# A change to a kernel

A Trainium2 kernel in Tile. Each change is traced through the code before it is run; then its result is given, and at the end why.

## The inputs

From the reference program:

~~~python
D_MODEL = 2048
BATCH = 1
SEQ = 256
DEPTH = 1
N_META = 16
CONV_CH = D_MODEL
CONV_WIDTH = 31
GLA_HEADS = 4
GLA_DK = D_MODEL // 2 // GLA_HEADS
GLA_DV = D_MODEL // GLA_HEADS
GLA_GATE_RANK = 16
GLA_TAU = 16.0
GLA_CHUNK = 64
PEER_HEADS = 8
PEER_NKEYS = 128
PEER_N = PEER_NKEYS * PEER_NKEYS
PEER_DK = 256
PEER_TOPK = 16
PEER_TOKEN_BLOCK = 128
EPS = 1e-6
COL_CONV = 2 * CONV_CH
COL_Q = GLA_HEADS * GLA_DK
COL_K = GLA_HEADS * GLA_DK
COL_V = GLA_HEADS * GLA_DV
COL_R = GLA_HEADS * GLA_DV
COL_A = GLA_GATE_RANK
COL_MERGE = 2 * D_MODEL
COL_TOTAL = COL_CONV + COL_Q + COL_K + COL_V + COL_R + COL_A + COL_MERGE
N_MEM = 256
N_MIXERS = 2
EXPAND = 2
INNER = EXPAND * D_MODEL
XA_HEADS = 4
XA_WIDTH = INNER // 4
XA_DIM = XA_WIDTH // XA_HEADS
MIX_WIDTH = INNER - XA_WIDTH
DN_HEAD_DIM = 128
DN_V_HEADS = MIX_WIDTH // DN_HEAD_DIM
DN_QK_HEADS = DN_V_HEADS // 2
DN_QK_WIDTH = DN_QK_HEADS * DN_HEAD_DIM
DN_CONV = 4
DN_CHUNK = 64
SB_HEAD_DIM = 128
SB_BLOCK = 128
def setup_inputs(seed=0):
    out = dict(first_inputs(seed))
    for name, value in second_inputs(seed + 1).items():
        if name != "x":
            out[name + "_2"] = value
    return out
def setup_inputs(seed=0):
    import zlib
    import numpy as np
    out = dict(_drawn_inputs(seed))
    spreads = {}
    factors = {'conv_ln_g': 2.966,
     'conv_ln_b': 3.087,
     'gla_norm_g': 3.449,
     'norm_g_2': 3.802,
     'mem_norm_g_2': 8.0,
     'xa_q_norm_g_2': 8.0,
     'xa_k_norm_g_2': 8.0,
     'dn_out_norm_g_2': 6.136}
    for name, (base, spread) in spreads.items():
        noise = np.random.default_rng([zlib.crc32(name.encode()), seed]).standard_normal(out[name].shape)
        drawn = base * np.exp(spread * noise) if base else spread * noise
        out[name] = __import__('jax').numpy.asarray(drawn.astype(out[name].dtype))
    for name, factor in factors.items():
        out[name] = (out[name] * factor).astype(out[name].dtype)
    return out
~~~

## The kernel

This version passes the check below. Parts that the changes do not touch are left out, as marked.

~~~python
import math
from contextlib import ExitStack
import concourse.bass as bass
import concourse.tile as tile
from concourse import mybir
F32 = mybir.dt.float32
F32R = mybir.dt.float32r
I32 = mybir.dt.int32
U32 = mybir.dt.uint32
BF = mybir.dt.bfloat16
AF = mybir.ActivationFunctionType
OP = mybir.AluOpType
AX = mybir.AxisListType
PSUM = bass.MemoryType.PSUM
D = 2048
KT = D // 128
NT = 256
NM = 16
# ... lines 19 to 25 left out
class Background:
    def __init__(self):
        self.work = []
        self.busy = False
        self.fine = False
    def add(self, gen, rate):
        self.work.append([gen, rate, 0.0])
        return self.work[-1]
    def tick(self, fine=False):
        if self.busy or fine != self.fine:
            return
        self.busy = True
        for w in list(self.work):
            w[2] += w[1] / 16.0 if fine else w[1]
            while w[2] >= 1.0:
                w[2] -= 1.0
                if next(w[0], StopIteration) is StopIteration:
                    self.work.remove(w)
                    break
        self.busy = False
    def drain(self, item=None):
        self.busy = True
        for w in list(self.work):
            if item is None or w is item:
                for _ in w[0]:
                    pass
                self.work.remove(w)
        self.busy = False
def build(tc, I, out):
    nc = tc.nc
    V, S, T, G = nc.vector, nc.scalar, nc.tensor, nc.gpsimd
    ctx = ExitStack()
    with ctx:
        _build(tc, nc, V, S, T, G, ctx, I, out)
def _build(tc, nc, V, S, T, G, ctx, I, out):
    def pool(name, bufs=1, **kw):
        return tc.tile_pool(name=name, bufs=bufs, reuse_waits="tile", **kw)
    cst = ctx.enter_context(pool("cst"))
    hp = ctx.enter_context(pool("hp"))
    st = ctx.enter_context(pool("stream", bufs=2))
    sm = ctx.enter_context(pool("small", bufs=4))
    pxp = ctx.enter_context(ExitStack())
    xp = pxp.enter_context(pool("xp"))
    ps = ctx.enter_context(pool("ps", bufs=2, space=PSUM))
    def acc():
        return ps.tile([128, 512], F32, name="acc", tag="acc", bufs=4)
    def ptp():
        return ps.tile([128, 512], F32, name="tp", tag="tp", bufs=2)
    def pmm():
        return ps.tile([128, 512], F32, name="mm", tag="mm", bufs=2)
    bg = Background()
    HL = 4
# ... lines 78 to 83 stand in the diff
    nc.sync.dma_start(meta, I["meta_tokens"])
    h = hp.tile([128, 2, D], F32, name="h")
    for t in range(2):
        nc.sync.dma_start(h[:, t], I["x"][0, t * 128:(t + 1) * 128, :])
    ident = cst.tile([128, 128], F32, name="ident")
    triu = cst.tile([128, 128], F32, name="triu")
    mneg = cst.tile([128, 128], F32, name="mneg")
    tok = cst.tile([128, 2], F32, name="tok")
    iota_b = cst.tile([128, 16], BF, name="iota_b")
    ones = cst.tile([128, 128], F32, name="ones")
    lev0 = cst.tile([128, 128], F32, name="lev0")
    plv = ctx.enter_context(ExitStack())
# ... lines 96 to 99 left out
    with pool("setup") as su:
        jp = su.tile([128, 128], I32, name="jp")
        G.iota(jp, pattern=[[1, 128]], base=0, channel_multiplier=-1)
        col = su.tile([128, 128], I32, name="col")
        G.iota(col, pattern=[[1, 128]], base=0, channel_multiplier=0)
        row = su.tile([128, 128], I32, name="row")
        G.iota(row, pattern=[[0, 128]], base=0, channel_multiplier=1)
        V.tensor_scalar(ident, jp, 0.0, None, op0=OP.is_equal)
        V.tensor_scalar(triu, jp, 0.0, None, op0=OP.is_ge)
        upper = su.tile([128, 128], F32, name="upper")
        V.tensor_scalar(upper, jp, 0.0, None, op0=OP.is_gt)
        V.tensor_scalar(mneg, triu, 1.0, BIG, op0=OP.subtract, op1=OP.mult)
# ... lines 112 to 116 left out
        V.tensor_tensor(row, row, col, op=OP.bitwise_xor)
# ... lines 118 to 126 left out
        rows = su.tile([5, 128], F32, name="xrows")
# ... lines 128 to 134 left out
        T.transpose(p[:, :5], rows, ident[:5, :5])
        V.tensor_copy(xag, p[:, :5])
        V.tensor_scalar(xag[:, 0:2], xag[:, 0:2], 1.0 / 16.0, None, op0=OP.mult)
# ... lines 138 to 140 left out
    def split_store(hi, lo, src, scale=None):
        if scale is None:
            S.copy(hi, src)
            V.tensor_sub(lo, src, hi)
        else:
            S.activation(hi, src, AF.Copy, scale=scale)
# ... lines 147 to 160 stand in the diff
        lo = st.tile([128] + shape, F32R, name="lo", tag="lo", bufs=HL)
        return hi, lo
    def stream(src, nk, n, tick=True):
        raw = load(src, [nk, n])
        if tick:
            bg.tick()
        for f in range(2):
            hi, lo = split_tiles([nk // 2, n])
            split_store(hi, lo, raw[:, f * (nk // 2):(f + 1) * (nk // 2)])
            yield f * (nk // 2), hi, lo
    def mm3(o, lh, ll, rh, rl, start, stop):
        T.matmul(o, lhsT=lh, rhs=rh, start=start, stop=False)
        T.matmul(o, lhsT=lh, rhs=rl, start=False, stop=False)
        T.matmul(o, lhsT=ll, rhs=rh, start=False, stop=stop)
        if o.shape[-1] > 256:
            bg.tick(True)
        bg.tick(True)
# ... lines 178 to 185 stand in the diff
                    for kk in range(4):
                        k = kg * 8 + k0 + kk
# ... lines 188 to 197 stand in the diff
                    for kk in range(2):
                        k = kg * 4 + k0 + kk
                        mm3(a[t], xh[:, k, ts], xl[:, k, ts], hi[:, kk], lo[:, kk], k == 0, k == nk - 1)
        return a
    def rsqrt(v, shape, wk=None):
        r = (wk or sm).tile(shape, F32, name="rs_r")
        u = (wk or sm).tile(shape, F32, name="rs_u")
        V.tensor_scalar(u.bitcast(I32), v.bitcast(I32), 1, None, op0=OP.logical_shift_right)
        V.tensor_scalar(r.bitcast(I32), u.bitcast(I32), -1.0, float(0x5F3759DF), op0=OP.mult, op1=OP.add)
        V.tensor_scalar(v, v, -0.5, None, op0=OP.mult)
        for _ in range(3):
            V.tensor_mul(u, r, r)
            V.tensor_mul(u, u, v)
            V.scalar_tensor_tensor(r, u, 1.5, r, op0=OP.add, op1=OP.mult)
        return r
    def rstd_of(ss, n, shape, wk=None):
        v = (wk or sm).tile(shape, F32, name="rs_v")
        V.tensor_scalar(v, ss, 1.0 / n, EPS, op0=OP.mult, op1=OP.add)
        return rsqrt(v, shape, wk)
    def square_sums(srcs, junk):
        ss = sm.tile([128, len(srcs)], F32, name="ssn")
        if any(n < 128 for _, n, _ in srcs):
            V.memset(ss, 1.0)
        for i, (x, n, _) in enumerate(srcs):
            S.activation(junk[:n], x, AF.Square, accum_out=ss[:n, i:i + 1])
# ... lines 223 to 230 stand in the diff
            for t, x in enumerate(srcs):
                S.activation(bv[:, q % 2, t], x[:, q * 512:(q + 1) * 512], AF.Copy, scale=rs[:, t:t + 1])
        scale(0)
        yield
        for k in range(KT):
            if k % 4 == 0 and k < 12:
                scale(k // 4 + 1)
            p = (ptp, pmm)[k % 2]()
            for t in range(2):
                T.transpose(p[:, t * 128:(t + 1) * 128], chunk(bv[:, k // 4 % 2, t], k % 4), ident)
            split_store(xh[:, k], xl[:, k], p[:, :NT], gcol(k))
# ... lines 242 to 246 left out
        for i, (_, n, o) in enumerate(toks):
# ... lines 248 to 253 left out
        a = xp.tile([128, KT, n], F32R, name="xh", tag="xh")
        b = xp.tile([128, KT, n], F32R, name="xl", tag="xl")
        return a, b
    w_in = I["w_in"][0]
    xh, xl = x_tiles(NM + NT)
    toks = [(meta, NM, 0), (h[:, 0], 128, NM), (h[:, 1], 128, NM + 128)]
    rB = along(nw1, rstd_of(square_sums(toks, nw1.tile([128, D], F32, name="junk")), D, [128, 3]), toks)
# ... lines 261 to 268 left out
    table = tc.dram_tile([128 * 128 * NT, 1], F32, name="table")
    zq = iter(range(16))
    def zeros(x):
        z = cst.tile([128, 128], F32, name="zero", tag="zero", bufs=1)
        V.tensor_scalar(z.bitcast(I32), x.bitcast(I32), 0, None, op0=OP.bitwise_and)
        nc.gpsimd.dma_start(table.rearrange("(q p a b) o -> q p a (b o)", q=16, p=128, b=128)[next(zq)],
                            z[:, None, :].to_broadcast([128, 16, 128]))
# ... lines 276 to 289 left out
    def log_decays():
# ... lines 291 to 301 left out
        for l, n, o in zip(la, (NM, 128, 128), (0, NM, NM + 128)):
            for c in range(2):
                cs = slice(c * 512, (c + 1) * 512)
# ... lines 305 to 329 left out
    ca = h.rearrange("p a (b t) -> p (a b) t", t=NT)
# ... lines 331 to 369 left out
    bg.drain()
# ... lines 371 to 374 left out
    def gla_core(hd, kT, qT, vt, vm, rs):
        fd = slice(2 * hd, 2 * hd + 2)
        bb = b[:, fd]
        kk = kT[:, :, NM:]
        att = gp.tile([128, 2, 128], F32, name="att")
        p = pmm()
        for c in range(2):
            cs = slice(c * 128, (c + 1) * 128)
# ... lines 383 to 387 left out
        for lv in range(7):
# ... lines 389 to 393 left out
            E = gw.tile([128, 2, NT], F32, name="E")
            Pv = gw.tile([128, 2, NT], F32, name="P")
            b0, b1 = halves(bb)
            e0, e1 = halves(E)
# ... lines 398 to 406 left out
            for c in range(2):
                cs = slice(c * 128, (c + 1) * 128)
# ... lines 409 to 424 left out
        for dst, n, o in ((kdm, NM, 0), (kd0, 128, NM)):
# ... lines 426 to 436 left out
        for c in range(2):
            cs = slice(c * 128, (c + 1) * 128)
# ... lines 439 to 452 left out
            S.activation(sq.rearrange("p d t -> p (d t)"), po, AF.Square, accum_out=ss)
            r = rstd_of(ss, 512, [128, 1])
            V.scalar_tensor_tensor(rs[:, c], po, r, rs[:, c], op0=OP.mult, op1=OP.mult)
            yield
        for f in range(4):
            p = ptp()
            for c in range(2):
                T.transpose(p[:, c * 128:(c + 1) * 128], rs[:, c, f * 128:(f + 1) * 128], ident)
            k = hd * 4 + f
            S.activation(ot[:, k], p[:, :NT], AF.Copy, scale=pcol(GN, k))
# ... lines 463 to 492 stand in the diff
        qT = gw.tile([128, 2, NT], F32, name="qT")
        for f, a in enumerate(proj_w(w_in, C_Q + hd * 256, xh, xl, NT, NM)):
            S.activation(qT[:, f], a, AF.Copy, scale=1.0 / 16.0)
        rs = gw.tile([128, 2, 512], F32, name="rs")
        for t, a in enumerate(proj_a(w_in, 0, KT, C_R + hd * 512, xh, xl, NM)):
            S.activation(rs[:, t], a, AF.Silu)
        vT = [gp.tile([128, NM + NT], F32, name=f"vT{f}") for f in range(4)]
        for g in range(2):
            for f, a in enumerate(proj_w(w_in, C_V + hd * 512 + g * 256, xh, xl, NM + NT)):
                S.copy(vT[2 * g + f], a)
        if core is not None:
            bg.drain(core)
        vt = gp.tile([128, 2, 512], F32, name="vt")
        vm = gp.tile([NM, 512], F32, name="vm")
        for dst, n, o in ((vm, NM, 0), (vt[:, 0], 128, NM), (vt[:, 1], 128, NM + 128)):
            p = ptp()
            for f in range(4):
                T.transpose(p[:n, f * 128:(f + 1) * 128], vT[f][:, o:o + n], ident)
            S.copy(dst, p[:n])
        core = bg.add(gla_core(hd, kT, qT, vt, vm, rs), 3.5)
    bg.drain()
    pgl.close()
    pmx = ctx.enter_context(ExitStack())
    m = pmx.enter_context(pool("mx")).tile([128, 2, D], F32, name="m")
    pot = ctx.enter_context(ExitStack())
    potp = pot.enter_context(pool("oth"))
    oth = potp.tile([128, KT, NT], F32R, name="oth")
    otl = potp.tile([128, KT, NT], F32R, name="otl")
    for q in range(4):
        fs = slice(q * 4, q * 4 + 4)
        split_store(oth[:, fs], otl[:, fs], ot[:, fs])
    phg.close()
    phg, hgp, hgw = conv_pools()
    hg = hgp.tile([128, 16 - FA, 14 + NM + NT], F32, name="hg")
    V.memset(hg[:, :, :14], 0.0)
    def conv():
        yield from taps(hg, FA, 16 - FA)
        phg.close()
        with pool("ln", side="right") as ln:
            def total(x):
                p = pmm()
                T.matmul(p[:, :NT], lhsT=ones, rhs=x, start=True, stop=True)
                return p[:, :NT]
            s8 = ln.tile([128, 4, NT], F32, name="s8")
            V.tensor_add(s8, ca[:, 0:4], ca[:, 4:8])
            V.tensor_add(s8, s8, ca[:, 8:12])
            yield
            V.tensor_add(s8, s8, ca[:, 12:16])
# ... lines 541 to 543 left out
            V.tensor_scalar(mu, total(s8[:, 0]), 1.0 / D, None, op0=OP.mult)
# ... lines 545 to 574 left out
    for cb in range(4):
        cs = slice(cb * 512, (cb + 1) * 512)
# ... lines 577 to 585 left out
    bg.drain()
    pyc = ctx.enter_context(ExitStack())
    yp = pyc.enter_context(pool("yc"))
    ych = yp.tile([128, KT, NT], F32R, name="ych")
    ycl = yp.tile([128, KT, NT], F32R, name="ycl")
    bg.add(conv_parts(ych, ycl), 1.0)
    pg1 = ctx.enter_context(ExitStack())
    g1 = pg1.enter_context(pool("g1")).tile([128, 2, D], F32, name="g1")
    for cb in range(4):
        for t, a in enumerate(proj_a(w_in, 0, KT, C_G + cb * 512, xh, xl, NM)):
            S.activation(g1[:, t, cb * 512:(cb + 1) * 512], a, AF.Tanh, scale=0.5)
        zeros(g1[:, 0, cb * 512:cb * 512 + 128])
    bg.drain()
# ... lines 599 to 606 stand in the diff
    with pool("ycw", bufs=2) as yw:
        for cb in range(4):
            cs = slice(cb * 512, (cb + 1) * 512)
            for t, a in enumerate(proj_a(I["w_conv_out"][0], 0, KT, cb * 512, ych, ycl)):
                u = yw.tile([128, 512], F32, name="u")
                V.scalar_tensor_tensor(u, g1[:, t, cs], 1.0, a, op0=OP.add, op1=OP.mult)
                V.tensor_add(m[:, t, cs], m[:, t, cs], u)
            zeros(u[:, :128])
            for k in range(cb * 4, cb * 4 + 4):
                p = ptp()
                for t in range(2):
                    T.transpose(p[:, t * 128:(t + 1) * 128], m[:, t, k * 128:(k + 1) * 128], ident)
                split_store(mth[:, k], mtl[:, k], p[:, :NT], half)
    pg1.close()
# ... lines 621 to 639 stand in the diff
    xh, xl = x_tiles()
    ss = n2.tile([128, 2], F32, name="ssq")
    V.tensor_reduce(ss, ss4, axis=AX.X, op=OP.add)
    rB = along(n2, rstd_of(ss, D, [128, 2]), [(h[:, 0], 128, 0), (h[:, 1], 128, 128)])
    for k in range(KT):
        xs = n2.tile([128, NT], F32, name="xs", bufs=2)
        V.tensor_mul(xs, hT[:, k], rB)
        split_store(xh[:, k], xl[:, k], xs, n2g[:, k:k + 1])
    pn2.close()
    pcw.close()
    plv.close()
# ... lines 651 to 686 stand in the diff
    gts = tkp.tile([128, 8, 2, 16], F32, name="gts")
    before = []
    def top16(vals, idx, src, work):
        V.max(vals[:, 0:8], src)
        V.max_index(idx[:, 0:8], vals[:, 0:8], src)
        V.match_replace(work, in_to_replace=vals[:, 0:8], in_values=src, imm_value=-3.0e38)
        V.max(vals[:, 8:16], work)
        V.max_index(idx[:, 8:16], vals[:, 8:16], work)
    def choose_head(hd, sc, ts):
        nt, ns = len(ts), len(ts) * 16
        ti = tkp.tile([128, 2, 2, 16], U32, name="ti")[:, :nt]
# ... lines 698 to 712 left out
            w = tkp.tile([128, 112], F32, name="w2")
# ... lines 714 to 732 left out
        V.tensor_tensor(pa[:, 1], fif, sf[:, 0], op=OP.subtract)
        yield
        sg = tkp.tile([128, 2], F32, name="sg")[:, :nt]
        V.tensor_reduce(sg, ge, axis=AX.X, op=OP.add)
        V.reciprocal(sg, sg)
        V.tensor_tensor(ge, ge, sg[:, :, None].to_broadcast([128, nt, 16]), op=OP.mult)
        eq = tkp.tile([128, 2, 32, 16], BF, name="eq")[:, :, :ns]
        V.tensor_tensor(eq, pa[:, :, :, None].to_broadcast([128, 2, ns, 16]),
                        iota_b[:, None, None, :].to_broadcast([128, 2, ns, 16]), op=OP.is_equal)
        for t in range(nt):
            e4 = eq[:, :, t * 16:(t + 1) * 16]
# ... lines 744 to 750 stand in the diff
        for t in ts:
            for s in range(16):
                d = G.indirect_dma_start(
                    out=table, out_offset=bass.IndirectOffsetOnAxis(ap=idx[:, hd, t, s:s + 1].bitcast(U32), axis=0),
                    in_=gts[:, hd, t, s:s + 1], in_offset=None, compute_op=OP.add)
                for hd0, t0, d0 in before:
                    if hd0 == hd or t0 != t:
                        tc.declare_no_dep(d.ins, d0.ins, reason="other tokens, or other experts of a head")
                before.append((hd, t, d))
# ... lines 760 to 767 left out
    with pool("pq") as pq:
        kT = pq.tile([128, 16, 128], F32, name="pkT")
        raw = st.tile([128, 8, 2, 128], F32, name="raw", tag="raw", bufs=RW)
# ... lines 771 to 773 left out
        for g in range(4):
            p = ptp()
            for j in range(4):
                T.transpose(p[:, j * 128:(j + 1) * 128], rk[:, g * 4 + j], ident)
            S.copy(kT[:, g * 4:g * 4 + 4], p.rearrange("p (j n) -> p j n", j=4))
        for g in range(8):
            qT = pq.tile([128, 2, NT], F32, name="pqT", bufs=2)
            for f, a in enumerate(proj_w(I["peer_wq"][0], g * 256, xh, xl, NT, quads=True)):
                S.copy(qT[:, f], a)
            p = pmm()
            for t in range(2):
                for j in range(2):
                    T.matmul(p[:, (t * 2 + j) * 128:(t * 2 + j + 1) * 128], lhsT=qT[:, j, t * 128:(t + 1) * 128],
                             rhs=kT[:, 2 * g + j], start=True, stop=True)
            sc = tkp.tile([128, 2, 2, 128], F32, name="sc", bufs=8)
            S.copy(sc, p.rearrange("p (t j n) -> p t j n", t=2, j=2))
# ... lines 790 to 818 stand in the diff
        x = xp.tile([128, 2, D], F32, name="memx", tag="xh")
        y = xp.tile([128, D], F32, name="memy", tag="xl")
        for t in range(2):
            nc.gpsimd.dma_start(x[:, t], I["mem_2"][0, t * 128:(t + 1) * 128, :])
        toks = [(x[:, 0], 128, 0), (x[:, 1], 128, 128)]
        ss = square_sums(toks, y)
        yield
# ... lines 826 to 839 stand in the diff
            vm2 = mkp.tile([128, 2, 1024], F32, name="vm2")
            pmt = ctx.enter_context(ExitStack())
            mtp = pmt.enter_context(pool("memt", side="right"))
            nfb = mtp.tile([128, D], F32, name="nfb")
            mh = mtp.tile([128, KT, NT], F32R, name="mh")
# ... lines 845 to 872 stand in the diff
    oxa = xap.tile([128, 2, 1024], F32, name="oxa")
    def heads_norm(wk, a, dst):
        q = wk.tile([128, 512], F32, name="hq", tag="hq")
        S.activation(q, a, AF.Square)
        ss = sm.tile([128, 2], F32, name="ss2")
        V.tensor_reduce(ss, q.rearrange("p (h d) -> p h d", h=2), axis=AX.X, op=OP.add)
        r = rstd_of(ss, 256, [128, 2])
        V.tensor_tensor(dst.rearrange("p (h d) -> p h d", h=2), a.rearrange("p (h d) -> p h d", h=2),
                        r[:, :, None].to_broadcast([128, 2, 256]), op=OP.mult)
    def heads_T(src, dst, f0, g0):
# ... lines 883 to 888 left out
    bg.fine = True
    ctx.enter_context(tc.manual_schedule(engines={mybir.EngineType.PE}))
# ... lines 891 to 893 left out
    xh, xl = x_tiles()
# ... lines 895 to 907 left out
        for _ in range(n):
            yield
        yield from work
    def decays(ds_):
        rws = I["dn_conv_w_2"][0].rearrange("j (f p) -> (j f) p", p=128)
        rows = []
        for n in range(2):
            rows.append(ds_.tile([96, 128], F32, name="drow"))
# ... lines 916 to 921 left out
        wh, wl = split_tiles([KT, 48])
# ... lines 923 to 976 left out
    with ExitStack() as pk:
        kvw = pk.enter_context(pool("kvw", bufs=2, side="right"))
        wkv = I["mem_w_kv_2"][0]
        with pool("norm3") as wk:
# ... lines 981 to 993 left out
            for cb in (0, 1):
                if cb == 1:
                    bg.add(later(5, norm_parts(sq, [h[:, 0], h[:, 1]], r2, lambda k: pcol(NG, k), xh, xl)), 6.0)
                for a in proj_a(wkv, 0, KT, cb * 512, mh, ml):
                    kn = kvw.tile([128, 512], F32, name="kn", bufs=4)
                    heads_norm(kvw, a, kn)
                    ks.append(kn)
            bg.drain()
            for t in range(2):
                V.tensor_scalar(h[:, t], h[:, t], r[:, t:t + 1], None, op0=OP.mult)
        ds_ = pk.enter_context(pool("dset", bufs=2))
        bg.add(decays(ds_), 1.3)
        for cb in (2, 3):
            bg.add(heads_T(ks[(cb - 2) * 2:(cb - 1) * 2], km, (cb - 2) * 4, 2), 1.3)
            for t, a in enumerate(proj_a(wkv, 0, KT, cb * 512, mh, ml)):
                S.copy(vm2[:, t, (cb - 2) * 512:(cb - 1) * 512], a)
        bg.drain()
    pmt.close()
    def attend(wk, cb, qs):
        qm = wk.tile([128, 4, 256], F32, name="qm", bufs=1)
        yield from heads_T(qs, qm, 0, 0)
        es, sums = [], []
        for t in range(2):
            p = pmm()
# ... lines 1018 to 1021 left out
            mx = sm.tile([128, 2], F32, name="mx")
# ... lines 1023 to 1056 left out
    def tmp(shape=(128, 4, 128)):
        return wk2.tile(list(shape), F32, name="w", tag="w")
# ... lines 1059 to 1092 left out
        for dst, c in ((q.rk, 0), (q.rq, 1)):
# ... lines 1094 to 1101 left out
        q.be = gp1.tile([128, 4], F32, name="be")
# ... lines 1103 to 1113 left out
    def delta(g, q, vT):
# ... lines 1115 to 1122 left out
        for t in range(2):
            ts = slice(t * 128, (t + 1) * 128)
# ... lines 1125 to 1133 left out
        for t in range(2):
            ts = slice(t * 128, (t + 1) * 128)
# ... lines 1136 to 1140 left out
            for c in range(2):
                for j in range(2):
                    js = slice(2 * j, 2 * j + 2)
                    dst = n_[:, j].rearrange("p c v -> p v c") if c == 0 else qe[:, js]
# ... lines 1145 to 1168 left out
        def compact(x, lv, h):
            c = tmp((128, 256))
            S.copy(c.rearrange("p (n w) -> p n w", w=2 << lv), part(x, lv, h))
            return c
# ... lines 1173 to 1190 left out
        for lv in range(1, 7):
# ... lines 1192 to 1207 left out
            for t in range(2):
# ... lines 1209 to 1216 left out
                up = part(Tm[t], lv, 0)
# ... lines 1218 to 1268 left out
            ss = gp2.tile([128, 4], F32, name="ss4")
# ... lines 1270 to 1295 left out
        for c, c0 in ((0, 1536), (1, 0)):
# ... lines 1297 to 1302 left out
    def values(g):
        vT = gp1.tile([128, 4, NT], F32, name="vT2", bufs=1)
        for v2 in range(2):
            c0 = 3072 + g * 512 + v2 * 256
# ... lines 1307 to 1312 left out
    def attended(g):
        cs = slice((g - 6) * 512, (g - 5) * 512)
# ... lines 1315 to 1318 left out
    def project_out(g, yh, yl, last=False):
        for cb in range(4):
            cs = slice(cb * 512, (cb + 1) * 512)
# ... lines 1322 to 1329 left out
    def attended_y(g):
        y = y_tiles()
        for _ in put_y([oxa[:, t, (g - 6) * 512:(g - 5) * 512] for t in range(2)], *y, None):
            pass
        return y
    with pool("att", bufs=2) as wk:
        qs = [[wk.tile([128, 512], F32, name=f"qn{cb}{t}", bufs=1) for t in range(2)] for cb in range(2)]
        queries(wk, 0, qs[0])
        queries(wk, 1, qs[1])
        att = bg.add(attend(wk, 0, qs[0]), 3.3)
        kq = keys_queries(0)
        bg.drain(att)
        bg.add(attend(wk, 1, qs[1]), 3.3)
        vT = values(0)
        bg.drain()
    pmk.close()
    gp2 = pd.enter_context(pool("dg", bufs=2))
    wk2 = pd.enter_context(pool("dt", bufs=6))
    for g in range(6):
        q = kq
        main = bg.add(delta(g, q, vT), (3.0, 3.0, 3.0, 3.0, 3.0, 2.35)[g])
        if g == 0:
            attended(6)
        else:
# ... lines 1354 to 1356 left out
            end = bg.add(ending(prev, zs, y), 1.5)
# ... lines 1358 to 1366 left out
        else:
            bg.drain(end)
            project_out(g - 1, *y)
        if g < 5:
            bg.drain()
# ... lines 1372 to 1375 left out
    bg.drain(main)
    bg.add(wrap_up(q, zs), 1.5)
    project_out(7, *y)
    bg.drain()
    y = y_tiles()
    for _ in y_out(q, y):
# ... lines 1382 to 1388 left out
def kernel(**inputs):
    import numpy as _np
    import concourse.bacc as _bacc
    import concourse.tile as _tile
    from concourse import mybir as _mybir
    from concourse.bass_utils import run_bass_kernel_spmd as _run
    nc = _bacc.Bacc("TRN2", target_bir_lowering=False, num_devices=1)
    arrays, args = {}, {}
    for name in _INS:
        a = _np.ascontiguousarray(inputs[name])
        arrays[f"in_{name}_dram"] = a
        args[name] = nc.dram_tensor(f"in_{name}_dram", a.shape, _mybir.dt.from_np(a.dtype), kind="ExternalInput").ap()
    outs = []
    for i, (shape, dtype) in enumerate(_OUTS):
        dt = _mybir.dt.from_np(_np.dtype(dtype))
        outs.append(nc.dram_tensor(f"out_{i}_dram", shape, dt, kind="ExternalOutput").ap())
    with _tile.TileContext(nc, schedule_with_timeline_sim=True) as tc:
        build(tc, args, outs[0])
    r = _run(nc, [arrays], core_ids=[0])
    return r.results[0]["out_0_dram"]
~~~

## The check

Each version is built for the chip and then run in the instruction-level simulator with its race detector on. The run must end, and the outputs must be finite and agree with the reference within bounds. A version can fail by a data race, a semaphore race, a deadlock, NaN or inf, wrong values, a read of memory that it has not written, or a refusal by the build. The simulator fills memory that was never written with NaN and refuses most reads of bytes that still belong to an earlier tile. Tile gives a tile its slot at its first write; tiles of one tag take their slots in the order in which the code first writes them, while other ready work may be reordered; a deadlock over slots is found when the kernel is built. The race detector takes semaphore waits and drains, with what follows from them, as order. Queue order serves between TensorE's matmuls and transposes, except in the row-tile case below; on another engine it does not order a compute instruction's write after an earlier compute instruction's read, whatever the distance. It also counts as data races, when nothing orders them, two engines on one PSUM bank and 32-partition quadrant, reads included; two matmuls from different row tiles of one tiling mode into one bank and quadrant; and two Pool instructions in which different Q7 cores both read or both write the same 16 partitions, the cores being counted from each operand's start partition. A wait on an engine's compute instruction covers its earlier compute instructions. Most reads of SBUF or PSUM bytes last written under another tensor's name are refused, padding included.

## Change 1, to the kernel above

~~~diff
--- before.py
+++ after.py
@@ -78,6 +78,10 @@
     RW = 4
     HB = 10
     CH = 2.5
+    ND = 32
+    NS = 112
+    NR = 128
+    RD = 6
     pn1 = ctx.enter_context(ExitStack())
     nw1 = pn1.enter_context(pool("norm1"))
     meta = nw1.tile([NM, D], F32, name="meta", bufs=1)
@@ -147,14 +151,8 @@
             V.scalar_tensor_tensor(lo, src, scale, hi.bitcast(F32), op0=OP.mult, op1=OP.subtract)
     def load(src, shape):
         raw = st.tile([128] + shape, F32, name="raw", tag="raw", bufs=RW)
-        if isinstance(src, list):
-            for q, x in enumerate(src):
-                nc.sync.dma_start(raw[q * 32:(q + 1) * 32], x)
-        elif len(src.shape) == 4:
-            for g in range(2):
-                nc.sync.dma_start(raw[:, g * 4:g * 4 + 4], src[:, g])
-        else:
-            nc.sync.dma_start(raw, src)
+        for dst, x in src(raw) if callable(src) else [(raw, src)]:
+            nc.sync.dma_start(dst, x)
         return raw
     def split_tiles(shape):
         hi = st.tile([128] + shape, F32R, name="hi", tag="hi", bufs=HL)
@@ -178,8 +176,11 @@
     def proj_w(w, c0, xh, xl, nt, t0=0, quads=False):
         a = [acc() for _ in range(2)]
         for kg in range(2):
-            src = w[kg * 1024:(kg + 1) * 1024, c0:c0 + 256]
-            src = src.rearrange("(g p k) n -> p g k n", g=2, k=4) if quads else src.rearrange("(k p) n -> p k n", p=128)
+            src = w[kg * 1024:(kg + 1) * 1024, c0:c0 + 256].rearrange("(k p) n -> p k n", p=128)
+            if quads:
+                v = w[:, c0:c0 + 256].rearrange("(r j p k) n -> r j p k n", r=4, j=4, k=4)
+                src = lambda raw: [(raw[r * 32:(r + 1) * 32, j * 4:j * 4 + 4], v[r, kg * 2 + j])
+                                   for j in range(2) for r in range(4)]
             for k0, hi, lo in stream(src, 8, 256):
                 for f in range(2):
                     fs = slice(f * 128, (f + 1) * 128)
@@ -188,10 +189,13 @@
                         mm3(a[f][:, :nt], hi[:, kk, fs], lo[:, kk, fs], xh[:, k, t0:t0 + nt], xl[:, k, t0:t0 + nt],
                             k == 0, k == KT - 1)
         return [x[:, :nt] for x in a]
-    def proj_a(w, r0, nk, c0, xh, xl, t0=0):
+    def proj_a(w, r0, nk, c0, xh, xl, t0=0, quad=None):
         a = [acc() for _ in range(2)]
         for kg in range(nk // 4):
             src = w[r0 + kg * 512:r0 + (kg + 1) * 512, c0:c0 + 512].rearrange("(k p) n -> p k n", p=128)
+            if quad is not None:
+                v = w[kg * 512:(kg + 1) * 512].rearrange("(k p) (r j n) -> k j p r n", p=128, r=4, j=4)
+                src = lambda raw: [(raw[:, k].rearrange("p (r n) -> p r n", r=4), v[k, quad]) for k in range(4)]
             for k0, hi, lo in stream(src, 4, 512):
                 for t in range(2):
                     ts = slice(t0 + t * 128, t0 + (t + 1) * 128)
@@ -223,8 +227,6 @@
         return ss
     def chunk(x, k):
         return x[:, k * 128:(k + 1) * 128]
-    def chunk4(x, k):
-        return x.rearrange("p (g c k) -> p g k c", g=4, k=4)[:, k // 4, k % 4]
     def norm_parts(buf, srcs, rs, gcol, xh, xl):
         bv = buf.rearrange("p (b t c) -> p b t c", b=2, t=2)
         def scale(q):
@@ -463,30 +465,38 @@
             yield
     U = I["peer_u"][0]
     CR = 6.3
-    PRE = [1, 3, 4]
+    PRE = [4, 5, 6, 7, 12, 13, 14, 15, 16, 17, 18, 19]
     NU = len(PRE)
     UA = 1
-    utd = tc.dram_tile([NU, 4, 128, 4, 512], F32, name="utd")
-    def u_rows(q, kg):
-        return load([U[q * 512:(q + 1) * 512, kg * 512 + r * 128:kg * 512 + (r + 1) * 128]
-                     .rearrange("(b p) d -> p b d", p=32) for r in range(4)], [16, 128])
-    def turn(dst, raw, kk):
-        V.transpose(dst.rearrange("p (b e) -> p b e", b=16), raw.rearrange("p b (e k) -> p k b e", k=4)[:, kk])
+    utd = tc.dram_tile([NU, 128, KT, 128], F32, name="utd")
+    def fetch(dst, rows, ids):
+        G.indirect_dma_start(out=dst, out_offset=None, in_=rows,
+                             in_offset=bass.IndirectOffsetOnAxis(ap=ids.bitcast(U32), axis=0))
+    def u_rows(e):
+        if e < ND:
+            return load(lambda raw: [(raw[r * 32:(r + 1) * 32], U[e * 128:(e + 1) * 128, r * 512:(r + 1) * 512]
+                                      .rearrange("(b p) d -> p b d", p=32)) for r in range(4)], [4, 512])
+        raw = load(lambda raw: [], [4, 512])
+        for n in range(4):
+            fetch(raw[:, n], U.rearrange("e (r f) -> (e r) f", r=4), ids["u"][:, n, e - ND:e - ND + 1])
+        return raw
+    def turn(dst, raw, j):
+        V.transpose(dst.rearrange("p k (b e) -> p k b e", b=4),
+                    raw.rearrange("p b (j e k) -> p j k b e", j=4, k=4)[:, j])
     def u_ahead(up):
-        for i, q in enumerate(PRE):
-            for kg in range(4):
-                raw = u_rows(q, kg)
-                for k2 in range(2):
-                    tu = up.tile([128, 2, 512], F32, name="tua")
-                    for k in range(2):
-                        turn(tu[:, k], raw, k2 * 2 + k)
-                    nc.gpsimd.dma_start(utd[i, kg, :, k2 * 2:k2 * 2 + 2], tu)
-                    yield
+        for i, e in enumerate(PRE):
+            raw = u_rows(e)
+            for f in range(2):
+                tu = up.tile([128, 8, 128], F32, name="tua")
+                for j in range(2):
+                    turn(tu[:, j * 4:j * 4 + 4], raw, f * 2 + j)
+                nc.gpsimd.dma_start(utd[i, :, f * 8:f * 8 + 8], tu)
+                yield
     upl = pgl.enter_context(pool("ua"))
     core = None
     for hd in range(GH):
         if hd == UA:
-            bg.add(u_ahead(upl), 8 * NU / (12.0 * (4 - UA)) * 1.05)
+            bg.add(u_ahead(upl), 2 * NU / (12.0 * (4 - UA)) * 1.05)
         kT = gw.tile([128, 2, NM + NT], F32, name="kT")
         for f, a in enumerate(proj_w(w_in, C_K + hd * 256, xh, xl, NM + NT)):
             S.copy(kT[:, f], a)
@@ -599,8 +609,9 @@
     pn2 = ctx.enter_context(ExitStack())
     n2 = pn2.enter_context(pool("norm2", side="right"))
     n2g = n2.tile([128, KT], F32, name="n2g")
-    nc.gpsimd.dma_start(n2g.rearrange("p (g k) -> p g k", g=4),
-                        I["norm2_g"][0].rearrange("(g p k) -> p g k", g=4, k=4))
+    for r in range(4):
+        nc.gpsimd.dma_start(n2g[r * 32:(r + 1) * 32].rearrange("p (j k) -> p j k", j=4),
+                            I["norm2_g"][0, r * 512:(r + 1) * 512].rearrange("(j p k) -> p j k", j=4, k=4))
     ss4 = n2.tile([128, 2, 4], F32, name="ss4")
     mth = xp.tile([128, KT, NT], F32R, name="mth", tag="xh")
     mtl = xp.tile([128, KT, NT], F32R, name="mtl", tag="xl")
@@ -621,19 +632,24 @@
     pyc.close()
     hT = pn2.enter_context(pool("hT", side="right")).tile([128, KT, NT], F32, name="hT")
     if True:
-        for cb in range(4):
-            cs = slice(cb * 512, (cb + 1) * 512)
-            for t, a in enumerate(proj_a(I["w_out"][0], 0, KT, cb * 512, mth, mtl)):
-                hc = h[:, t, cs]
-                V.tensor_add(hc, hc, a)
-                S.activation(n2.tile([128, 512], F32, name="junk", bufs=2), hc, AF.Square,
-                             accum_out=ss4[:, t, cb:cb + 1])
-            zeros(h[:, 0, cb * 512:cb * 512 + 128])
-            for k in range(cb * 4, cb * 4 + 4):
+        for j in range(4):
+            hq = []
+            for t, a in enumerate(proj_a(I["w_out"][0], 0, KT, 0, mth, mtl, quad=j)):
+                hc = h[:, t].rearrange("p (r j n) -> p r j n", r=4, j=4)[:, :, j]
+                x = n2.tile([128, 512], F32, name="hq", bufs=3)
+                xr = x.rearrange("p (r n) -> p r n", r=4)
+                V.tensor_tensor(xr, hc, a.rearrange("p (r n) -> p r n", r=4), op=OP.add)
+                S.activation(n2.tile([128, 512], BF, name="junk", bufs=1), x, AF.Square, accum_out=ss4[:, t, j:j + 1])
+                hq.append(x)
+            zeros(hq[0][:, :128])
+            for k in range(4):
                 p = ptp()
                 for t in range(2):
-                    T.transpose(p[:, t * 128:(t + 1) * 128], chunk4(h[:, t], k), ident)
-                S.copy(hT[:, k], p[:, :NT])
+                    T.transpose(p[:, t * 128:(t + 1) * 128], hq[t].rearrange("p (n k) -> p k n", k=4)[:, k], ident)
+                S.copy(hT[:, j * 4 + k], p[:, :NT])
+            for t in range(2):
+                S.copy(h[:, t].rearrange("p (r j n) -> p r j n", r=4, j=4)[:, :, j],
+                       hq[t].rearrange("p (r n) -> p r n", r=4))
     pmx.close()
     pxp.close()
     xp = ctx.enter_context(pool("xq"))
@@ -651,36 +667,41 @@
     NQ = 32
     Vv = I["peer_v"][0]
     pge = ctx.enter_context(ExitStack())
-    gel = pge.enter_context(pool("gel", bufs=HB, side="right"))
+    gel = pge.enter_context(pool("gel", bufs=ND // 2 - 7, side="right"))
     tup = pge.enter_context(pool("tu", bufs=2, side="right"))
+    pg8 = ctx.enter_context(ExitStack())
+    gel8 = pg8.enter_context(pool("gel8", bufs=8, side="right"))
     gels = {}
-    def u_parts(q, kg):
-        if q in PRE:
-            yield from stream(utd[PRE.index(q), kg], 4, 512, False)
+    def u_parts(e):
+        if e in PRE:
+            for k0, hi, lo in stream(utd[PRE.index(e)], KT, 128, False):
+                yield k0, hi, lo
             return
-        raw = u_rows(q, kg)
-        for k2 in range(2):
-            hi, lo = split_tiles([2, 512])
-            tu = tup.tile([128, 2, 512], F32, name="tu")
-            for kk in range(2):
-                turn(tu[:, kk], raw, k2 * 2 + kk)
+        raw = u_rows(e)
+        for f in range(2):
+            hi, lo = split_tiles([8, 128])
+            tu = tup.tile([128, 8, 128], F32, name="tu")
+            for j in range(2):
+                turn(tu[:, j * 4:j * 4 + 4], raw, f * 2 + j)
             split_store(hi, lo, tu)
-            yield k2 * 2, hi, lo
-    def hidden(q):
-        a = [pmm() for _ in range(2)]
-        for kg in range(4):
-            for k0, hi, lo in u_parts(q, kg):
-                for e in range(4):
-                    es = slice(e * 128, (e + 1) * 128)
-                    for kk in range(2):
-                        k = kg * 4 + k0 + kk
-                        mm3(a[e // 2][:, e % 2 * NT:(e % 2 + 1) * NT], hi[:, kk, es], lo[:, kk, es], xh[:, k], xl[:, k],
-                            k == 0 and e % 2 == 0, k == KT - 1 and e % 2 == 1)
-            yield
-        g = gel.tile([128, 4, NT], F32, name="gel")
+            yield f * 8, hi, lo
+    ids = {}
+    def hidden(e2):
+        a = pmm()
         for e in range(2):
-            S.activation(g[:, e * 2:e * 2 + 2], a[e].rearrange("p (e t) -> p e t", e=2), AF.Gelu)
-        gels[q] = g
+            for k0, hi, lo in u_parts(e2 * 2 + e):
+                for kk in range(8):
+                    k = k0 + kk
+                    mm3(a[:, e * NT:(e + 1) * NT], hi[:, kk], lo[:, kk], xh[:, k], xl[:, k],
+                        k == 0 and e == 0, k == KT - 1 and e == 1)
+            if e == 0:
+                yield
+        g = (gel8 if e2 < 8 else gel).tile([128, 2, NT], F32, name="gel")
+        S.activation(g, a.rearrange("p (e t) -> p e t", e=2), AF.Gelu)
+        gels[e2] = g
+        yield
+    pix = ctx.enter_context(ExitStack())
+    ixp = pix.enter_context(pool("ix"))
     ptk = ctx.enter_context(ExitStack())
     tkp = ptk.enter_context(pool("tk"))
     idx = tkp.tile([128, 8, 2, 16], I32, name="idx")
@@ -744,7 +765,7 @@
             V.tensor_tensor(e4, e4, tf[:, t, :, None, :].to_broadcast([128, 2, 16, 16]), op=OP.mult)
         ii = tkp.tile([128, 2, 32], F32, name="ii")[:, :, :ns]
         V.tensor_reduce(ii, eq, axis=AX.X, op=OP.add)
-        V.scalar_tensor_tensor(ii[:, 0], ii[:, 1], 128.0, ii[:, 0], op0=OP.mult, op1=OP.add)
+        V.scalar_tensor_tensor(ii[:, 0], ii[:, 0], 128.0, ii[:, 1], op0=OP.mult, op1=OP.add)
         for t in range(nt):
             V.tensor_scalar(idx[:, hd, ts[t]], ii[:, 0, t * 16:(t + 1) * 16], 256.0, tok[:, ts[t]:ts[t] + 1], op0=OP.mult, op1=OP.add)
         yield
@@ -790,29 +811,117 @@
             scs.append(sc)
             if g == 0:
                 bg.add(choose(), CH)
-    for q in range(HB):
-        for _ in hidden(q):
+    for e2 in range(ND // 2):
+        for _ in hidden(e2):
             bg.tick()
     bg.drain()
     ptk.close()
+    def compact():
+        ev = rdp.tile([128, NR], I32, name="ev", bufs=1)
+        G.iota(ev, pattern=[[128, NR]], base=0, channel_multiplier=1)
+        rev = rdp.tile([128, NR], F32, name="rev", bufs=1)
+        V.tensor_scalar(rev, ev, -1.0, 128.0 * NR, op0=OP.mult, op1=OP.add)
+        used = rdp.tile([128, NR], F32, name="used", bufs=1)
+        cum = rdp.tile([128, NR + 1], F32, name="cum", bufs=1)
+        V.memset(cum[:, ND:ND + 1], float(ND))
+        order = tc.dram_tile([128 * NR, 1], I32, name="order")
+        put = []
+        for c in range(ND, NR, RD):
+            cs = slice(c, c + RD)
+            rd = rdp.tile([128, RD, NT], F32, name="rd")
+            nc.gpsimd.dma_start(rd, table.rearrange("(i p t) o -> p i (t o)", p=128, t=NT)[:, cs])
+            mx = rdp.tile([128, RD], F32, name="mx")
+            V.tensor_reduce(mx, rd, axis=AX.X, op=OP.max)
+            V.tensor_scalar(used[:, cs], mx, 0.0, None, op0=OP.is_gt)
+            for k in range(c, c + RD):
+                V.tensor_add(cum[:, k + 1:k + 2], cum[:, k:k + 1], used[:, k:k + 1])
+            p = pmm()
+            T.matmul(p[:, :RD], lhsT=triu, rhs=used[:, cs], start=True, stop=False)
+            T.matmul(p[:, :RD], lhsT=ones, rhs=cum[:, cs], start=False, stop=True)
+            V.scalar_tensor_tensor(mx, used[:, cs], -1.0, rev[:, cs], op0=OP.add, op1=OP.mult)
+            pos = rdp.tile([128, RD], I32, name="pos")
+            V.scalar_tensor_tensor(pos, p[:, :RD], -1.0, mx, op0=OP.add, op1=OP.subtract)
+            for k in range(RD):
+                d = G.indirect_dma_start(
+                    out=order, out_offset=bass.IndirectOffsetOnAxis(ap=pos[:, k:k + 1].bitcast(U32), axis=0),
+                    in_=ev[:, c + k:c + k + 1], in_offset=None)
+                for d0 in put:
+                    tc.declare_no_dep(d.ins, d0.ins, reason="other places")
+                put.append(d)
+            yield
+        p = pmm()
+        T.matmul(p[:, :1], lhsT=ones, rhs=cum[:, NR:NR + 1], start=True, stop=True)
+        ids["n"] = ixp.tile([128, 1], I32, name="count")
+        V.tensor_copy(ids["n"], p[:, :1])
+        n = NR - ND
+        rows = rdp.tile([n, 128], I32, name="rows", bufs=1)
+        nc.gpsimd.dma_start(rows, order.rearrange("(b p) o -> b (p o)", p=128)[ND:])
+        yield
+        of = rdp.tile([n, 128], F32, name="of", bufs=1)
+        V.tensor_copy(of, rows)
+        oq = rdp.tile([n, 4, 4, 32], F32, name="oq", bufs=1)
+        for r in range(4):
+            V.tensor_scalar(oq[:, :, r], of.rearrange("b (n e) -> b n e", n=4), 4.0, float(r), op0=OP.mult, op1=OP.add)
+        p = ptp()
+        for k in range(4):
+            T.transpose(p[:, k * n:(k + 1) * n], oq[:, k].rearrange("b r e -> b (r e)"), ident[:n, :n])
+        ids["u"] = ixp.tile([128, 4, n], I32, name="iu")
+        V.tensor_copy(ids["u"], p[:, :4 * n].rearrange("p (k b) -> p k b", k=4))
+        p = ptp()
+        T.transpose(p[:, :n], of, ident[:n, :n])
+        ids["g"] = ixp.tile([128, n], I32, name="ig")
+        V.tensor_copy(ids["g"], p[:, :n])
+        ids["v"] = ixp.tile([128, 2, n], I32, name="iv")
+        for k in range(2):
+            V.tensor_scalar(ids["v"][:, k], p[:, :n], 2.0, float(k), op0=OP.mult, op1=OP.add)
+        yield
     pwt = ctx.enter_context(ExitStack())
-    wp = pwt.enter_context(pool("wt", bufs=4))
+    wp = pwt.enter_context(pool("wt", bufs=8))
     pww = pwt.enter_context(ExitStack())
     ww = pww.enter_context(pool("wtw", bufs=2))
-    def weigh(q):
-        wh = wp.tile([128, 4, NT], F32R, name="wh")
-        wl = wp.tile([128, 4, NT], F32R, name="wl")
-        gq = ww.tile([128, 4, NT], F32, name="gq")
-        nc.gpsimd.dma_start(gq, table.rearrange("(p i t) o -> p i (t o)", p=128, t=NT)[:, q * 4:q * 4 + 4])
-        for e2 in range(2):
-            es = slice(e2 * 2, e2 * 2 + 2)
-            wf = ww.tile([128, 2, NT], F32, name="wf", bufs=1)
-            V.tensor_mul(wf, gels[q][:, es], gq[:, es])
-            split_store(wh[:, es], wl[:, es], wf)
+    def weigh(e2, wp, ww):
+        wh = wp.tile([128, 2, NT], F32R, name="wh")
+        wl = wp.tile([128, 2, NT], F32R, name="wl")
+        gq = ww.tile([128, 2, NT], F32, name="gq", bufs=3)
+        if e2 * 2 < ND:
+            nc.gpsimd.dma_start(gq, table.rearrange("(i p t) o -> p i (t o)", p=128, t=NT)[:, e2 * 2:e2 * 2 + 2])
+        else:
+            for e in range(2):
+                k = e2 * 2 + e - ND
+                fetch(gq[:, e], table.rearrange("(e t) o -> e (t o)", t=NT), ids["g"][:, k:k + 1])
+        wf = ww.tile([128, 2, NT], F32, name="wf")
+        V.tensor_mul(wf, gels[e2], gq)
+        split_store(wh, wl, wf)
         return wh, wl
+    def v_parts(e2, hf):
+        if e2 * 2 < ND:
+            return stream(Vv[e2 * 256:(e2 + 1) * 256, hf * 1024:(hf + 1) * 1024].rearrange("(b p) d -> p b d", p=128),
+                          2, 1024)
+        def gather(raw):
+            for e in range(2):
+                k = e2 * 2 + e - ND
+                fetch(raw[:, e], Vv.rearrange("e (h f) -> (e h) f", h=2), ids["v"][:, hf, k:k + 1])
+            return []
+        return stream(gather, 2, 1024)
+    def add_values(e0, ne, hf, cur):
+        a = [[acc() for _ in range(2)] for _ in range(2)]
+        for e2 in range(ne):
+            for e, hi, lo in v_parts(e0 + e2, hf):
+                wh, wl = cur[e2]
+                for t in range(2):
+                    ts = slice(t * 128, (t + 1) * 128)
+                    for c in range(2):
+                        cs = slice(c * 512, (c + 1) * 512)
+                        mm3(a[t][c], wh[:, e, ts], wl[:, e, ts], hi[:, 0, cs], lo[:, 0, cs],
+                            e2 == 0 and e == 0, e2 == ne - 1 and e == 1)
+            yield e2
+        for t in range(2):
+            for c in range(2):
+                cs = slice(hf * 1024 + c * 512, hf * 1024 + (c + 1) * 512)
+                V.tensor_add(h[:, t, cs], h[:, t, cs], a[t][c])
     def all_hidden():
-        for q in range(HB, NQ):
-            yield from hidden(q)
+        for e2 in range(ND // 2, NS // 2):
+            yield from hidden(e2)
     def memory(nfb, mh, ml):
         g = I["normf_g"]
         nc.gpsimd.dma_start(nfb, bass.AP(tensor=g.tensor, offset=g.offset, ap=[[0, 128], [1, D]]))
@@ -826,14 +935,30 @@
         rs = rstd_of(ss, D, [128, 2])
         yield
         yield from norm_parts(y, [x[:, 0], x[:, 1]], rs, lambda k: pcol(MG, k), mh, ml)
-    cur = [weigh(q) for q in range(4)]
-    bg.add(all_hidden(), 1.0)
-    for g in range(NQ // 4):
+    cur = [weigh(e2, wp, ww) for e2 in range(8)]
+    pg8.close()
+    prd = ctx.enter_context(ExitStack())
+    rdp = prd.enter_context(pool("rd", bufs=2, side="right"))
+    bg.add(compact(), 1.0)
+    VG = NS // 16
+    for g in range(VG):
         nxt = []
-        if g == NQ // 4 - 1:
+        if g == VG - 1:
             bg.drain()
             pww.close()
             pge.close()
+            with tc.If(nc.values_load(ids["n"][0:1, 0:1]) > NS * 128):
+                with ExitStack() as more:
+                    gel = more.enter_context(pool("gel2", bufs=2))
+                    tup = more.enter_context(pool("tu2", bufs=2))
+                    w2 = more.enter_context(pool("wt2", bufs=2))
+                    for e2 in range(NS // 2, NR // 2):
+                        for _ in hidden(e2):
+                            pass
+                        c2 = [weigh(e2, w2, w2)]
+                        for hf in range(2):
+                            for _ in add_values(e2, 1, hf, c2):
+                                pass
             pmk = ctx.enter_context(ExitStack())
             mkp = pmk.enter_context(pool("mk", side="right"))
             km = mkp.tile([128, 8, 256], F32, name="km")
@@ -845,28 +970,22 @@
             ml = mtp.tile([128, KT, NT], F32R, name="ml")
             bg.add(memory(nfb, mh, ml), 1.4)
         for hf in range(2):
-            a = [[acc() for _ in range(2)] for _ in range(2)]
-            for e2 in range(8):
-                r0 = (g * 16 + e2 * 2) * 128
-                src = Vv[r0:r0 + 256, hf * 1024:(hf + 1) * 1024].rearrange("(b p) d -> p b d", p=128)
-                for e, hi, lo in stream(src, 2, 1024):
-                    w = e2 * 2 + e
-                    wh, wl = cur[w // 4]
-                    for t in range(2):
-                        ts = slice(t * 128, (t + 1) * 128)
-                        for c in range(2):
-                            cs = slice(c * 512, (c + 1) * 512)
-                            mm3(a[t][c], wh[:, w % 4, ts], wl[:, w % 4, ts], hi[:, 0, cs], lo[:, 0, cs],
-                                w == 0, w == 15)
-                if hf == 1 and e2 % 2 == 1 and g + 1 < NQ // 4:
-                    nxt.append(weigh(g * 4 + 4 + e2 // 2))
-            for t in range(2):
-                for c in range(2):
-                    cs = slice(hf * 1024 + c * 512, hf * 1024 + (c + 1) * 512)
-                    V.tensor_add(h[:, t, cs], h[:, t, cs], a[t][c])
+            for e2 in add_values(g * 8, 8, hf, cur):
+                if g == 1 and hf == 0 and e2 == 7:
+                    bg.drain()
+                    prd.close()
+                    bg.add(all_hidden(), 2.0)
+                    rate = bg.work[-1]
+                if hf == 1 and g + 1 < VG:
+                    while g * 8 + 8 + e2 not in gels:
+                        bg.tick()
+                    nxt.append(weigh(g * 8 + 8 + e2, wp, ww))
+            if g == 1 and hf == 1:
+                rate[1] = 1.0
         cur = nxt
     bg.drain()
     pwt.close()
+    pix.close()
     w2 = I["dn_w_in_2"][0]
     pxa = ctx.enter_context(ExitStack())
     xap = pxa.enter_context(pool("xa"))
~~~

### Trace

1. Hunks in diff order.
 - Constants ND=32, NS=112, NR=128, RD=6.
 - `load` takes a callable that yields (dst, src) pairs.
 - `proj_w(quads=True)`: new row order of weights. `proj_a(quad=)`: strided output columns.
 - `u_rows`/`turn`/`utd`: one 128-expert block per raw tile, tag "raw", 8 KiB.
 - `n2g`: four DMAs. The `w_out` loop uses tiles "hq" and a BF "junk".
 - Pools gel (9), gel8 (8), tu, ix. `hidden` works on two blocks in one `pmm` bank.
 - `ii` index order swapped, table read as `(i p t)`.
 - `compact`, DRAM tile `order`, pool rd, dict `ids`.
 - `weigh`, `v_parts`, `add_values` on pairs; wt with 8 bufs; a `tc.If` for blocks 112..127; a new main loop.

2. `load`. Are lambdas bound late to a wrong `kg`? `stream` calls `load` at its first next, inside the same `kg` trip, so `v` and `kg` hold the right values. The lambda in `u_rows(e>=ND)` and `gather` return an empty list, and `fetch` fills the raw tile: four [128,512] parts, or two [128,1024] parts. Every byte is written before `split_store` or `turn` reads it.

3. Feature order. `turn`: raw partition r*32+p, block b, column j*128+4e+k holds U[b*32+p, r*512+j*128+4e+k]. The 32x32 transpose puts it on partition r*32+e, chunk j*4+k, column b*32+p. Both operands have three free dims, last one 32. For f=1, j=1 the argument is 3 and chunks 12..15 are filled. `hq` column r*128+n holds feature r*512+j*128+n. `"p (n k) -> p k n"` sends n=r*32+e, k to chunk j*4+k, partition r*32+e: the same map. `n2g[r*32+p, j*4+k]` takes r*512+j*128+4p+k: same. `v[r, kg*2+j]` into `raw[r*32.., j*4..]`: same, with k=kg*8+j*4+k. All four agree.

4. `w_out` loop. Does the residual stay whole? `hc` has columns r*512+j*128+n and quad j of `w` picks the same ones, four `[128,4,128]` DMAs per kg. The `S.copy` writes back the same view after the transposes. "hq" has 3 bufs and two per trip: the second of trip 1 waits for the first of trip 0, whose last reader (`S.copy`) is issued earlier in program order, so no cycle forms. `junk` is BF but is never read, and the accumulator `ss4` is F32. All of `ss4[:, t, j]` is written for j=0..3. `zeros` is still called four times here, so the sixteen pieces of `table` stay covered.

5. Table index. `ii0*128+ii1` times 256 plus token. `(i p t)` gives block i=ii0, partition ii1, and expert i*128+p is what `hidden` computes for block i. The old order had p major with the old `(p i t)`; both halves changed together.

6. `compact` numbers. range(32,128,6) gives 16 trips, last 122..127. `cum[:,32]`=32, and ones over 128 partitions gives 4096. `triu` as lhsT gives the inclusive count down the partitions. Used: pos = 4096+U-1. Unused: pos = 4096+U-1+16384-ev; for ev=4096, U=0 it is 16383, and for ev=16383 unused it is 4096+U_total. Unused experts fill downward from the top and used ones upward, so the result is a permutation of 4096..16383. Is any word of `order` read unwritten? `[ND:]` starts at word 4096, so none. All values stay at or below 65535, exact in fp32.

7. `compact` initialisation. `cum` columns 33..128 are written by the chain `k+1`, `used[:, cs]` before the matmuls, and `rev`, `ev` in full. The matmul pair `start=True` then `start=False` on the same six columns accumulates. `pos` has one PSUM input. Scatters in `put` have no mutual order; step 6 makes their words disjoint, so none is needed. Does the read of `order` wait for all 96? It carries no `declare_no_dep`, so only writer pairs are exempted. The tracker's handling of a reader after such writers is not printed.

8. Index tables. `oq[b, n, r, e]` = 4*id+r. Transposing `oq[:, k]` (96 by 128) yields partition r*32+e, column b; 4*96=384 columns fit a 512-word bank. `fetch(raw[:, n])` at that id reads row id, quarter r, matching step 3 with b=n. `ids["g"]` puts expert position p on partition p, and `ids["v"]` is 2*id+hf, matching `"e (h f) -> (e h) f"`. The hidden output partition is n*32+e', the same position.

9. `hidden` accumulation. One bank holds e=0 in columns 0..255 and e=1 in 256..511. Start is set only at k=0, e=0. The Trainium skill's PSUM page says a `first_mm` clears bits for the bank's written quadrants and a later flagless matmul overwrites where the bit is clear; e=1 has no start and its columns are clear, so it overwrites then adds. The layout is sound.

10. Slots. First loop: e2 0..7 in gel8 (8), 8..15 in gel (8 of 9). `weigh(0..7)` precedes `pg8.close()`. g=0, hf=1 weighs 8..15 with the dense read. At g=1, hf=0, e2=7: drain, close rd, start `all_hidden` at 2 per tick. The four accumulators are open, but `compact` takes only mm and tp. g=1, hf=1, e2=0: the tick of the load runs two nexts, gels[16] is set, then weighed. g=2: eight ticks give 24..27, then half a pair per load; e2=7 needs 31 and has it. Last: g=5 needs 55 and `all_hidden` stops at 55, so the `while` ends. At most about five gels wait, below 9. wt: the ninth `wh` takes the slot of `cur[0]`, whose last matmul is before the yield of e2=0 in hf=1. No cycle.

11. Are `ids` present at first use? `u_rows(32)` runs first after the drain at g=1, and `fetch(gq)` at e2=16 later still. Both follow `compact`.

12. Coverage of blocks 112..127. If the count is at most 14336, those positions hold only experts whose table row is zero. Otherwise the `tc.If` body runs each pair 56..63. Closures see the rebound `gel` and `tup`, pool bufs of 2 serve one pair at a time, and `bg` is empty. `ids["n"]` was written before. Both arms give the right sum. `values_load` internals are not printed.

13. Pool stacks. Right side: gel, tu, gel8, then rd in its place, closed before `pge`. Left: ix, tk closed, wt, wtw closed, `more` closed. Order is kept.

14. Space at the last g, in bytes: stream 65536, h 16384, xq 32768, wt 32768, mk 16384, memt 8192+32768, sum 204800. ix: iu 1536, iv 768, ig 384, count 32: 2720, sum 207520. Visible constants (six of 512) 3072, small about 768: 211360 of about 212,800. About 1.4 KiB remain for the left-out column tables and others. Visible terms fit; the total cannot be completed.
 Elsewhere: gel+gel8 34 KiB against 40 before; rd about 17.5 KiB replaces gel8's 16 while gel itself is 22 KiB smaller than the old pool. n2 grows by 3 KiB in a phase whose other pools are partly left out.

15. Weighing. No printed line gives a wrong index, unwritten read, race or cycle. The riskiest new access is the gather through `ids["u"]`, closed by the permutation of step 6 and the drain before `all_hidden`. The remaining risk is space in step 14 and the `If`. A pass is the forecast.

Verdict before the run: it passes the check (chance of passing: 77 in 100).

### Result

The version passed the check.

## Why change 1 passed

A near version deadlocked:

~~~text
DeadlockException: Deadlock detected!
Tile memx_27611 (needed by I-27613, InstDMACopy from kernel.py::939) is waiting for a slot of tag 'xh' of pool 'xq' (bufs=1); all of that tag's slots are held by xh_9736.
Tile hi_25479 (needed by I-25455, BassTileConditionalBlock from kernel.py::959) is waiting for a slot of tag 'hi' (without tag= or offset=, a tile's tag is its name) of pool 'stream' (bufs=4); all of that tag's slots are held by hi_25422, hi_25426, hi_25437, hi_25441.
If the tiles on a line above must be live at the same time, raise bufs= for their tag or give some of them another tag.
  line 1538, in kernel: with _tile.TileContext(nc) as tc:
~~~

From that version to this one (the hunks that bear on the fault; 16 others are left out):

~~~diff
--- before.py
+++ after.py
@@ -912,8 +904,8 @@
             return []
         return stream(gather, 2, 1024)
-    def add_values(e0, ne, hf, cur, ahead=()):
+    def add_values(e0, ne, hf, cur):
         a = [[acc() for _ in range(2)] for _ in range(2)]
         for e2 in range(ne):
-            for e, hi, lo in ahead[e2] if e2 < len(ahead) else v_parts(e0 + e2, hf):
+            for e, hi, lo in v_parts(e0 + e2, hf):
                 wh, wl = cur[e2]
                 for t in range(2):
@@ -954,5 +946,4 @@
         if g == VG - 1:
             bg.drain()
-            ahead = [list(v_parts(g * 8 + e2, 0)) for e2 in range(2)]
             pww.close()
             pge.close()
@@ -980,5 +971,5 @@
             bg.add(memory(nfb, mh, ml), 1.4)
         for hf in range(2):
-            for e2 in add_values(g * 8, 8, hf, cur, ahead if g == VG - 1 and hf == 0 else ()):
+            for e2 in add_values(g * 8, 8, hf, cur):
                 if g == 1 and hf == 0 and e2 == 7:
                     bg.drain()
~~~

The tightest place is the entry to the last value group. `hidden` and `add_values` inside `with tc.If(...)` must take `hi` and `lo` tiles from "stream", where `HL = 4`. This version draws value tiles lazily with `for e, hi, lo in v_parts(e0 + e2, hf):`, so each pair's matmuls come before the next tile in the code's order, and those of every tile drawn before the If stand before it. No split value tile therefore waits for a reader placed after the If.

The near version ran `ahead = [list(v_parts(g * 8 + e2, 0)) for e2 in range(2)]` before the If. Two pairs of two halves make four `hi` tiles, all four slots, and their matmuls stand after the conditional block. The message shows this: `hi_25479`, needed by the `BassTileConditionalBlock`, waits while `hi_25422`, `hi_25426`, `hi_25437` and `hi_25441` hold the tag. The other line, `memx` waiting for `xh_9736`, likely follows, because `hidden` in the If still reads `xh`.

The deciding rule comes from the message and the check: a tag's slot frees only after its holder's readers, and the If is scheduled as one unit. The failure is found at build, so nothing reached a chip.

The trace in hindsight. The forecast was right, but the deciding risk was not examined. Step 10 counts gel, wt and acc slots, and step 12 the pools made inside the If. Neither counts `hi`/`lo` at the If, so step 15's "No printed line gives" a cycle rested on an incomplete count.

One number is false. Step 14 has "rd about 17.5 KiB"; the tiles add up to 17568 bytes, 17.2 KiB. Its other sums hold.

Steps 7 (ordering of the `order` read), 12 (`values_load`) and 14 (left-out tiles) rested on unprinted matter. The pass settles space, and the `order` read in the simulated run. Whether that run took the If arm is not shown.

To carry over. When tiles are prefetched ahead of a `tc.If`, count the slots of each tag that they hold until readers after the block against the slots of the same tag that the block's body needs.
